# A change to a kernel

A Trainium2 kernel in raw Bass. Each change is traced through the code before it is run; then its result is given, and at the end why.

## The inputs

From the reference program:

~~~python
D_MODEL = 1024
BATCH = 1
SEQ = 256
DEPTH = 2
D_MIX = D_MODEL
SSD_INNER = D_MODEL // 2
SSD_HEAD_DIM = 64
SSD_HEADS = SSD_INNER // SSD_HEAD_DIM
SSD_GROUPS = 2
SSD_HEADS_PER_GROUP = SSD_HEADS // SSD_GROUPS
SSD_STATE = 64
SSD_CONV = 4
SSD_CHUNK = 128
SSD_CONV_DIM = SSD_INNER + 2 * SSD_GROUPS * SSD_STATE
DT_MIN = 0.001
DT_MAX = 0.1
MLA_HEADS = 4
MLA_Q_RANK = D_MODEL // 4
MLA_KV_RANK = D_MODEL // 8
MLA_NOPE = 64
MLA_ROPE = 32
MLA_V = 64
MLA_OUT = MLA_HEADS * MLA_V
MLA_SCALE = (MLA_NOPE + MLA_ROPE) ** -0.5
MLA_Q_BLOCK = 128
ROPE_THETA = 10000.0
GM_GROUPS = 4
GM_GROUP_DIM = 64
GM_WIDTH = GM_GROUPS * GM_GROUP_DIM
GM_CHUNK = 128
IN_SIZES = (SSD_INNER, SSD_INNER, SSD_GROUPS * SSD_STATE, SSD_GROUPS * SSD_STATE, SSD_HEADS,
            MLA_Q_RANK, MLA_KV_RANK, MLA_ROPE, GM_WIDTH, GM_WIDTH)
D_IN = sum(IN_SIZES)
D_FF = 2816
N_EXPERTS = 8
TOP_K = 2
DN_ALPHA = (2 * DEPTH) ** 0.25
DN_BETA = (8 * DEPTH) ** -0.25
LN_EPS = 1e-5
RMS_EPS = 1e-6
def setup_inputs(seed=0):
    out = dict(first_inputs(seed))
    for name, value in second_inputs(seed + 1).items():
        if name != "x":
            out[name + "_2"] = value
    return out
def setup_inputs(seed=0):
    import zlib
    import numpy as np
    out = dict(_drawn_inputs(seed))
    spreads = {}
    factors = {'ssd_conv_b': 3.813,
     'ssd_d': 4.956,
     'ssd_norm_w': 4.964,
     'mla_q_norm': 8.0,
     'mla_kv_norm': 8.0,
     'gm_ln_g': 8.0,
     'gm_ln_b': 8.0,
     'b_mod_2': 3.017,
     'norm_mix_2': 8.0,
     'moba_q_norm_2': 8.0,
     'moba_k_norm_2': 8.0,
     'moba_out_norm_2': 8.0,
     'diff_q_norm_2': 8.0,
     'diff_k_norm_2': 8.0,
     'diff_lambda_2': 4.617,
     'diff_subln_2': 8.0,
     'norm_ffn_2': 7.094}
    for name, (base, spread) in spreads.items():
        noise = np.random.default_rng([zlib.crc32(name.encode()), seed]).standard_normal(out[name].shape)
        drawn = base * np.exp(spread * noise) if base else spread * noise
        out[name] = __import__('jax').numpy.asarray(drawn.astype(out[name].dtype))
    for name, factor in factors.items():
        out[name] = (out[name] * factor).astype(out[name].dtype)
    return out
~~~

## The kernel

This version passes the check below. Parts that the changes do not touch are left out, as marked.

~~~python
from contextlib import ExitStack, nullcontext
import concourse.bass as bass
from concourse import mybir
F32 = mybir.dt.float32
I32 = mybir.dt.int32
F32R = mybir.dt.float32r
KEEP, WIDE = mybir.dt.bfloat16, 256
ALU = mybir.AluOpType
ACT = mybir.ActivationFunctionType
AXX = mybir.AxisListType.X
ALPHA = (2 * 2) ** 0.25
LAM_INIT = [0.2, 0.35550906759096926]
MLA_SCALE = 96 ** -0.5
NEG = -1e30
NS = 6
NH = 3
NG = 3
SLOT = 2048
# ... lines 19 to 21 left out
    def __init__(self, sem, when, by=1):
        self.sem, self.when, self.by, self.n = sem, when, by, 0
# ... lines 24 to 28 left out
    def last(self):
        return self.sem, self.n
class Counting:
    def wait_ge(self, sem, value):
        return self
    def then_inc(self, sem, by):
        return self
# ... lines 36 to 54 left out
        before, self.held[b] = self.held[b], key
# ... lines 56 to 59 left out
def hybrid_kernel(nc, a, out):
    ctx = ExitStack()
    with ctx:
# ... lines 63 to 67 left out
        def spaced(at=AT):
# ... lines 69 to 76 left out
        def signal(name, by=1):
            return Signal(ctx.enter_context(nc.semaphore("s_" + name)), when, by)
        ring, ring_lo = zip(*[sb_over(f"ring{i}", [128, SLOT], f"ring_lo{i}") for i in range(NS)])
# ... lines 80 to 94 left out
        acc = sb("acc", [128, 3072])
# ... lines 96 to 104 left out
        csil = sb("csil", [128, 16])
# ... lines 106 to 135 left out
        bank = [ctx.enter_context(nc.psum_tensor(f"bank{i}", [128, 512], F32)) for i in range(8)]
        Y = [bank[0:2], bank[2:4]]
# ... lines 138 to 175 left out
        ov1 = Y[0][0][:, :].rearrange("p (t h d) -> p t h d", t=2, h=4)
# ... lines 177 to 214 left out
        def half_of(v, half):
            return v[:, 512 * half:512 * half + 512].rearrange("p (t c) -> p t c", t=2)
        def acc_of(j):
            return acc[:, 1024 * j:1024 * j + 1024]
# ... lines 219 to 227 left out
        plan, where = [], {}
        def block(key, *parts):
            where[key] = len(plan)
            plan.append((key, parts))
# ... lines 232 to 235 left out
        def mod_src(m):
            if m < 4:
                return a["ada_w"][m // 2, m % 2]
            return a["w_mod_2"][(m - 4) // 2, :, 3072 * (m % 2):3072 * (m % 2) + 3072]
        def mods(*which):
            return [(("mod", m, j, p), (kview(2, 1024), krows(mod_src(m)[256 * p:256 * p + 256, 1024 * j:1024 * j + 1024])))
# ... lines 242 to 268 left out
        def weave(main, extra, lead=2, tail=1):
            res, e = [], 0
            for i, b in enumerate(main):
                res.append(b)
                upto = min(len(extra), max(0, -(-(i + 1 - lead) * len(extra) // (len(main) - lead - tail))))
                res += extra[e:upto]
                e = upto
            return res
        def put_blocks(blocks):
# ... lines 278 to 283 stand in the diff
            put_blocks(first_win[1 + i:2 + i] + own[i:i + 1] + next_[:n])
            next_ = next_[n:]
        put_blocks(first_win[8:] + next_ + rowblocks(("wout", 0), a["w_out"][0]))
        ON_PE = [("mod", 0, 0, 0), ("mod", 0, 1, 0)] + [("mod", 0, 2, p) for p in range(4)]
        FIRST = {("win", 0, 1280): ("win", 0, 1536), ("ffn", 0, "w1", 0, 0): ("ffn", 0, "w1", 0, 1), ("win", 1, 1280): ("win", 1, 1536),
                 ("win2", 0, 6): ("win2", 0, 7), ("ffn2", 0, "w1", 0, 0): ("ffn2", 0, "w1", 0, 1),
                 ("win2", 1, 6): ("win2", 1, 7), ("ffn2", 1, "w1", 0, 0): ("ffn2", 1, "w1", 0, 1)}
# ... lines 291 to 298 left out
        for l in range(2):
            win2 = [(("win2", l, i), (kview(8, 256), krows(a["w_in_2"][l][:, 256 * i:256 * i + 256]))) for i in WIN2]
            blocks = win2 + rowblocks(("wout2", l), a["w_out_2"][l])
            for i, b in enumerate(blocks):
# ... lines 303 to 305 left out
        split = [key for key, _ in plan if key[0] != "mod" and key not in WHOLE]
        turn_of = {key: i for i, key in enumerate(split)}
# ... lines 308 to 315 left out
        for m in range(8):
            for j in range(3):
# ... lines 318 to 325 left out
                n = where["mod", m, j, 3]
# ... lines 327 to 337 left out
        class Signals:
            def __init__(self, part):
                self.part = part
                self.prod, self.turn, self.small = (signal(f"{part}_{n}") for n in ("prod", "turn", "small"))
                self.hi, self.act = (signal(f"{part}_{n}") for n in ("hi", "act"))
                self.lo, self.vec = (signal(f"{part}_{n}") for n in ("lo", "vec"))
            def all(self):
                return self.prod, self.turn, self.small, self.hi, self.act, self.lo, self.vec
        main, many, few = Signals("main"), Signals("many"), Signals("few")
        s_acc, s_pool, s_drain = signal("acc"), signal("pool"), [signal("drain_" + e) for e in ("pe", "act", "dve")]
# ... lines 348 to 357 stand in the diff
                return main.act.sem, 0
            return when[name]
        def home(s, i):
            return s.part if moe0 + EARLY <= i <= moe1 else "main"
        def used_in(s, i):
            return s.part if moe0 <= i <= moe1 else "main"
        def use_of(s, key):
            return "use", "main" if key in WHOLE else used_in(s, turn_of[key]), key
        def tile_of(i):
            return ring_hi[i % NH], ring_lo[where[split[i]] % NS]
# ... lines 368 to 387 left out
        def tensor_program(pe):
# ... lines 389 to 407 left out
            def busy(n, *free, ps=None):
                ps = ps or Y[0][0]
                for z in free:
                    pe.wait_ge(*at(*z))
                for _ in range(n):
                    pe.matmul(ps[:, :], ones.bitcast(KEEP)[:, 0:128], cst[:, 0:WIDE].bitcast(KEEP), start=True, stop=True)
            def gemv(key):
                _, m, j, p = key
                w, ps = ring[where[key] % NS][:, :].rearrange("p (k c) -> p k c", k=2), Y[0][j]
                R.of_key["sum", m, j] = ps
                pe.wait_ge(*at("c silu"))
                pe.wait_ge(*at("arrived", where[key]))
                for k in range(2):
                    col = 2 * p + k + (0 if m < 4 else 8)
                    for i in range(8):
                        x = pe.matmul(ps[:, 64 * i:64 * i + 64], w[:, k, 128 * i:128 * i + 128], bc(csil[:, col:col + 1], [128, 64]), start=p == 0 and k == 0 and i == 0, stop=False)
                        if i % 4 == 3:
                            busy(1, ps=Y[1][1])
                x.then_inc(*main.prod(("mod used", m, j, p)))
            def first_gate(p):
                key = "mod", 0, 2, p
                w = ring[where[key] % NS][:, :].rearrange("p (k c) -> p k c", k=2)
# ... lines 430 to 433 left out
                pe.wait_ge(*at("arrived", where[key]))
                for k in range(2):
                    for h in range(2):
                        x = pe.matmul(R2.of("gatesum", 0, h)[:, :], bc(csil[:, 2 * p + k:2 * p + k + 1], [128, 128]), w[:, k, 512 * h:512 * h + 512],
                                      start=p == 0 and k == 0, stop=False)
                x.then_inc(*main.prod(("mod used", 0, 2, p)))
                if p == 3:
                    pe.wait_ge(*at("bias", 0, 2))
                    for h in range(2):
                        x = pe.matmul(R2.of("gatesum", 0, h)[:, :], ones, acc_of(2)[:, 512 * h:512 * h + 512], start=False, stop=True)
# ... lines 444 to 451 stand in the diff
                ps = psum("together", m)
                for j in range(2):
                    pe.wait_ge(*at("acc", m, j))
                    for i in range(8):
                        x = pe.matmul(ps[:, 8 * j + i:8 * j + i + 128], sums_at(m, j)[0][:, 128 * i:128 * i + 128], ones, start=True, stop=True)
                x.then_inc(*main.small(("sum", m, 0), ("sum", m, 1)))
            def summed(place):
                for m, j in sums.get(place, []):
# ... lines 460 to 462 left out
                    if j < 2:
                        ps = psum("sum", m, j)
                        pe.wait_ge(*at("acc", m, j))
# ... lines 466 to 468 left out
                    else:
                        pe.wait_ge(*at("acc", m, j))
# ... lines 471 to 474 left out
            def to_features(key, src, ready, steps=range(4), second_half=None, take=psum, fill=0):
                ban = {}
                if fill:
                    ban[steps[0]] = take(*key, steps[0])
                    busy(fill, ps=ban[steps[0]])
                for t in range(2):
                    for name in ready[t]:
                        pe.wait_ge(*at(*name))
                    for kk in steps:
# ... lines 484 to 487 left out
                        for i in range(2):
                            kc = 2 * kk + i
                            x = pe.transpose(ban[kk][:, 256 * i + 128 * t:256 * i + 128 * t + 128], src[:, t, 128 * kc:128 * kc + 128], ident)
# ... lines 491 to 502 left out
            def out_products(name, l, i, t, first, last, steps=range(2)):
                wh, wl = weights(main, name, l, i)
                for k in steps:
                    kc, z = 2 * i + k, slice(128 * t, 128 * t + 128)
                    for h in range(2):
                        c = slice(1024 * k + 512 * h, 1024 * k + 512 * h + 512)
                        x = product(Y[t][h][:, :], hh[:, kc, z], yl[:, kc, z], wh[:, c], wl[:, c], first and k == 0, last and k == 1)
                return x
            def last_blocks(name, l, *blocks):
                for i in blocks:
                    summed(turn_of[name, l, i])
                for t in range(2):
                    for h, i in ([(h, i) for i in blocks for h in range(2)] if t == 0 else [(h, i) for h in range(2) for i in blocks]):
# ... lines 516 to 518 left out
                        for k in range(2):
                            kc, z, c = 2 * i + k, slice(128 * t, 128 * t + 128), slice(1024 * k + 512 * h, 1024 * k + 512 * h + 512)
                            x = product(Y[t][h][:, :], hh[:, kc, z], yl[:, kc, z], wh[:, c], wl[:, c], False, i == blocks[-1] and k == 1)
                        if i == blocks[-1]:
                            x.then_inc(*main.prod(("Y", name, l, t, h), *([("use", "main", (name, l, i))] if t and h else [])))
                        elif t and h:
                            x.then_inc(*main.prod(("use", "main", (name, l, i))))
            def swiglu(s, keys, m, y_free):
                groups, unready = [(key, g) for key in keys for g in range(6)], [0, 1, 2, 3]
                for G, (key, g) in enumerate(groups):
# ... lines 529 to 556 left out
            def first_up(key, m, ban):
                w = ring[where[key] % NS][:, :].rearrange("p (k c) -> p k c", k=4)
                pe.wait_ge(*at("arrived", where[key]))
# ... lines 560 to 566 left out
            def down(s, key, i, tiles, y_free):
# ... lines 568 to 574 left out
                for t in tiles:
                    if t == 0:
                        pe.wait_ge(*at(s.part, *key, "u", g, h))
                    for c in range(2):
                        j, z = 2 * h + c, slice(128 * t, 128 * t + 128)
                        for hf in range(2):
                            w = slice(1024 * c + 512 * hf, 1024 * c + 512 * hf + 512)
                            x = product(Y[t][hf][:, :], fuh[g % 2][:, j, z], ful[g % 2][:, j, z], wh[:, w], wl[:, w], i == 0 and c == 0, i == 10 and c == 1)
# ... lines 583 to 586 left out
            def last_down(s, key):
# ... lines 588 to 590 left out
                def part(t, hf, i):
# ... lines 592 to 595 left out
                    for c in range(2):
                        w = slice(1024 * c + 512 * hf, 1024 * c + 512 * hf + 512)
                        j, z = 2 * h + c, slice(128 * t, 128 * t + 128)
                        x = product(Y[t][hf][:, :], fuh[g % 2][:, j, z], ful[g % 2][:, j, z], wh[:, w], wl[:, w], False, i == 10 and c == 1)
# ... lines 600 to 609 left out
            def attention(A, heads):
                n = len(heads)
                for i in range(n + 3):
# ... lines 613 to 619 left out
                    if 0 <= i - 3 < n:
                        h, P_ = heads[i - 3], Ps[:, (i - 3) % 2, :]
                        if "n" in h:
                            ps = psum(*A, "values", i - 3)
# ... lines 624 to 632 left out
                        x.then_inc(*main.small((*A, "values", i - 3)))
                    if i < n:
                        for c, (q, k) in enumerate(heads[i]["qk"]):
# ... lines 636 to 643 left out
            def mixer1(l, m):
# ... lines 645 to 650 left out
                def first_block():
                    key = "win", l, 1280
                    w = ring[where[key] % NS][:, :].rearrange("p (k c) -> p k c", k=8)
                    ps = psum(*M, "token", 1280)
                    pe.wait_ge(*at("arrived", where[key]))
# ... lines 656 to 682 left out
                def latents_turned():
                    for j, (k0, nk) in enumerate(((0, 2), (2, 1))):
# ... lines 685 to 703 left out
                def heads_turned():
                    for src, nm, ready in ((Qtok, "qT", "roped q"), (Ktok, "kT", "k tokens")):
                        for hp in range(2):
# ... lines 707 to 711 left out
                            for i in range(4):
                                h, t = 2 * hp + i // 2, i % 2
                                x = pe.transpose(ps[0:96, 128 * i:128 * i + 128], src[:, t, h, :], ident)
# ... lines 715 to 769 left out
                def spatial_weights():
                    ps = psum(*M, "ws")
                    pe.wait_ge(*at("ws", l))
                    for g in range(4):
                        x = pe.transpose(ps[:, 128 * g:128 * g + 128], wsr[:, g, :], ident)
                    x.then_inc(*main.turn((*M, "ws turned")))
# ... lines 776 to 783 left out
                def whole_block(i, y_free, first):
                    key = "wout", l, i
                    w = ring[where[key] % NS]
                    pe.wait_ge(*at("arrived", where[key]))
# ... lines 788 to 790 left out
                    for t in range(2):
                        for k in range(2):
                            for h in range(2):
                                c = 1024 * k + 512 * h
                                x = pe.matmul(Y[t][h][:, :], YT[:, 2 * i + k, 128 * t:128 * t + 128], w[:, c:c + 512], start=first and k == 0, stop=False)
# ... lines 796 to 814 left out
                mla = attention((*M, "mla"), mla_heads(l))
                next(mla)
                differences(1)
                next(mla)
                inputs_turned()
                token_block(2048, 168)
                next(mla)
                contents()
                next(mla)
                states()
                token_block(0, 256)
                next(mla)
# ... lines 827 to 829 left out
                next(mla)
                within_chunk(1)
                across_chunks()
                next(mla)
                spatial()
                late = [[(*M, "mla"), (*M, "gated")]] * 2
                to_features((*M, "yT"), YK, late, range(2, 4), fill=6)
                whole_block(2, [(*M, "mla")] + [("free", *key) for key in R2.held if key], True)
# ... lines 838 to 841 left out
            def mixer2(l, m):
                M = ("m2", l)
                fresh = [True]
                def first_project():
                    key = "win2", l, 6
                    w = ring[where[key] % NS][:, :].rearrange("p (k c) -> p k c", k=8)
                    ps = psum2(*M, "proj", 6)
                    pe.wait_ge(*at("arrived", where[key]))
# ... lines 850 to 880 left out
                def last_part(t, h, i):
# ... lines 882 to 884 left out
                    for k in range(2):
                        kc, z, c = 2 * i + k, slice(128 * t, 128 * t + 128), slice(1024 * k + 512 * h, 1024 * k + 512 * h + 512)
                        x = product(Y[t][h][:, :], hh[:, kc, z], yl[:, kc, z], wh[:, c], wl[:, c], False, i == 1 and k == 1)
                    names = [("use", "main", ("wout2", l, i))] if t and h else []
                    if i == 1:
                        names.append(("Y", "wout2", l, t, h))
# ... lines 891 to 912 left out
                if l == 0:
                    busy(12)
# ... lines 915 to 970 left out
            def gather_first(half):
                ps = psum("gather", 0, half)
                if half == 0:
                    pe.wait_ge(*at("few", "S", 0))
                for k in range(4):
                    kc = 4 * half + k
                    for t in range(2):
                        x = pe.matmul(ps[:, 128 * k:128 * k + 128], XN[:, t, 128 * kc:128 * kc + 128], ga_F[:, 0, t, 1, :], start=t == 0, stop=t == 1)
                x.then_inc(*main.small(("few", "gathered", 0, half)))
# ... lines 980 to 982 left out
            def moe_picked():
# ... lines 984 to 1026 left out
                def down(G):
# ... lines 1028 to 1031 left out
                    for i in results_of(g):
                        wh, wl = weights(s, "moe", e, "w2", i)
                        pe.wait_ge(*at("few", "uT", G))
                        for c in range(2):
                            z = slice(512 * (G % 2) + 256 * (i % 2) + 128 * c, 512 * (G % 2) + 256 * (i % 2) + 128 * c + 128)
                            for h in range(2):
                                w = slice(1024 * c + 512 * h, 1024 * c + 512 * h + 512)
                                x = product(Y[e % 2][h][:, :], uhf[:, z], ulf[:, z], wh[:, w], wl[:, w], i == 0 and c == 0, i == 10 and c == 1)
# ... lines 1040 to 1071 left out
                busy(4)
# ... lines 1073 to 1076 left out
            x.then_inc(*main.turn(("c turned",)))
            busy(11, ps=Y[1][1])
            gemv(ON_PE[0])
            pe.wait_ge(*at("pD rows"))
            x = pe.transpose(Y[1][0][:, 0:80], prmD[0:80, :], ident[0:80, 0:80])
            x.then_inc(*main.turn(("pD turned",)))
            to_features(("h", 0), XN, [[("xn", 0, 0)], [("xn", 0, 1)]])
# ... lines 1084 to 1090 stand in the diff
            pe.wait_ge(*at("pD"))
            pe.transpose(Y[1][0][:, 128:210], prmA[0:82, :], ident[0:82, 0:82])
            x = pe.transpose(Y[1][0][:, 256:292], prmB[0:36, :], ident[0:36, 0:36])
            x.then_inc(*main.turn(("pA turned",), ("pB turned",)))
            busy(3, ps=Y[1][1])
            mixer1(0, 0)
            summed((0, "end"))
            together(1)
            to_features(("h", 1), XN, [[("xn", 1, 0)], [("xn", 1, 1, 0)]], second_half=("xn", 1, 1, 1))
            busy(2, ("r", 0, 0, 0))
# ... lines 1101 to 1104 left out
            busy(2, ("r", 1, 0, 0))
# ... lines 1106 to 1109 left out
            busy(2, ("r", 2, 0, 0))
# ... lines 1111 to 1132 left out
            for l in range(2):
# ... lines 1134 to 1136 left out
                else:
                    summed((m, "start"))
                    busy(14)
                    busy(14, ("ln", 4, 1, "var"))
                    busy(14, ("x", 4, 0, 1))
                to_features(("h", m), XN, [[("n", m, 0)], [("n", m, 1, 0)]], second_half=("n", m, 1, 1))
                busy(2, *([("r", 5, 0, 0)] if l else []))
# ... lines 1144 to 1147 left out
                busy(2, ("r", m, 0, 0))
# ... lines 1149 to 1167 left out
        def sums_of(A, i, c):
            if A[-1] == "diff":
                return stat(4, *A, "sum", i)[:, 2 * c:2 * c + 2]
            n = 4 if A[-1] == "mla" else 8
            return stat(2 * n, *A, "sums").rearrange("p (t h) -> p t h", t=2)[:, :, i]
        def scalar_program(act):
            done, roots = [0], {}
            def high_halves(s, upto):
                while done[0] <= upto:
                    i = done[0]
                    n = where[split[i]]
                    act.wait_ge(*at("arrived", n))
# ... lines 1180 to 1186 left out
                    act.activation(ring_hi[i % NH][:, 0:z], ring[n % NS][:, 0:z], ACT.Copy).then_inc(*s.hi(("hi", home(s, i), i)))
# ... lines 1188 to 1264 left out
            def swiglu(s, *keys):
                groups = [(key, g) for key in keys for g in range(6)]
                for G, (key, g) in enumerate(groups):
# ... lines 1268 to 1294 left out
            def attention(A, heads, scale):
                n = len(heads)
                for i in range(n + 3):
# ... lines 1298 to 1301 left out
                    if 0 <= i - 3 < n and "lam" in heads[i - 3]:
                        act.wait_ge(*main.act.last())
                        act.wait_ge(*at(*A, "values", i - 3))
                        ps, r, ss = R.of(*A, "values", i - 3), stat(4, *A, "r", i - 3), stat(8, *A, "ss")
# ... lines 1306 to 1309 left out
                        x.then_inc(*main.act((*A, "o", i - 3), ("free", *A, "values", i - 3)))
# ... lines 1311 to 1320 left out
            def mixer1(l, m):
# ... lines 1322 to 1362 left out
                def latents_turned():
                    for j, (k0, nk) in enumerate(((0, 2), (2, 1))):
# ... lines 1365 to 1455 left out
                mla = attention((*M, "mla"), mla_heads(l), MLA_SCALE)
                next(mla)
                block(1792)
                differences(1)
                next(mla)
                inputs_turned()
                token_block(2048, 168)
                next(mla)
                contents()
                next(mla)
# ... lines 1466 to 1469 left out
                next(mla)
# ... lines 1471 to 1474 left out
                next(mla)
                next(mla)
# ... lines 1477 to 1484 left out
            def mixer2(l, m):
# ... lines 1486 to 1516 left out
                def half_squares(half):
                    act.wait_ge(*at(*M, "moba", "o", 4 * half + 3))
                    act.activation(half_of(XNf[:, 0:1024], half), YK[:, :, 256 * half:256 * half + 256], ACT.Square).then_inc(*main.act((*M, "moba squares", half)))
# ... lines 1520 to 1588 left out
            def first_rows():
# ... lines 1590 to 1594 left out
                for half in range(2):
                    if half:
                        act.wait_ge(*at("few", "hg", 0, 3))
                    z = slice(4 * half, 4 * half + 4)
                    act.activation(hgh[0][:, z, :], hg[0][:, z, :], ACT.Copy).then_inc(*main.act(("few", "hgh", 0, half)))
            def moe_all():
                swiglu(many, *[("moe", e) for e in range(8)])
            def moe_picked():
                s = few
                def rows_of(p, q, es):
                    ps = R.of("gather", p, q)
                    act.wait_ge(*at("few", "gathered", p, q))
                    for n, e in enumerate(es):
# ... lines 1608 to 1613 left out
                def high_rows(e, half):
                    z = slice(4 * half, 4 * half + 4)
                    for q in (2 * half, 2 * half + 1):
                        act.wait_ge(*at("few", "hg", e, q))
                    act.activation(hgh[e % 3][:, z, :], hg[e % 3][:, z, :], ACT.Copy).then_inc(*s.act(("few", "hgh", e, half)))
# ... lines 1619 to 1623 left out
                def results(e):
# ... lines 1625 to 1627 left out
                    for h in range(2):
                        z = slice(512 * h, 512 * h + 512)
                        act.activation(yh[:, z], Y[e % 2][h][:, :], ACT.Copy).then_inc(*s.act(("few", "yh", e, h)))
# ... lines 1631 to 1636 left out
                def group(G):
# ... lines 1638 to 1653 left out
                    if g == 0 and e % 2 and e < 7:
                        for half in range(2):
                            high_rows(e + 1, half)
# ... lines 1657 to 1679 left out
            def rows(tile, landed, r0, src):
                act.dma_start(tile[r0:r0 + src.shape[0], 0:src.shape[1]], src).then_inc(*landed)
# ... lines 1682 to 1686 left out
            act.activation(csil[:, :], R.of("c")[:, 0:16], ACT.Silu).then_inc(*main.act(("c silu",), ("free", "c")))
# ... lines 1688 to 1753 left out
        def vector_program(dve):
            vec = main.vec
            done, mods_left = [0], [key for key, _ in plan if key[0] == "mod" and key not in ON_PE]
            begins = {key[1:3]: key for key in reversed(mods_left)}
            def settled():
                dve.wait_ge(*vec.last())
            def gemv(key):
                _, m, j, p = key
                w, v = ring[where[key] % NS][:, :].rearrange("p (k c) -> p k c", k=2), sums_at(m, j)[0]
                if key == begins[m, j]:
# ... lines 1764 to 1769 stand in the diff
                    if key != begins[m, j] or k:
# ... lines 1771 to 1776 stand in the diff
                if j == 0:
                    dve.tensor_copy(cols[:, 0, 0:8], ps).then_inc(*vec(("cols", 0, 0)))
                    return
                dve.scalar_tensor_tensor(lnc[:, :], ps, 1.0, pD[:, 8:16], ALU.add, ALU.mult).then_inc(*vec())
                settled()
                dve.tensor_tensor(cols[:, 0, 0:8], cols[:, 0, 0:8], lnc[:, :], ALU.add)
                dve.scalar_tensor_tensor(cols[:, 0, 8:16], ps, 1.0, pD[:, 0:8], ALU.add, ALU.mult).then_inc(*vec(("cols", 0, 1)))
            def summed(place):
                for m, j in sums.get(place, []):
                    while ("mod", m, j, 3) in mods_left:
# ... lines 1787 to 1795 left out
            def together(m):
                for j in range(2):
                    while ("mod", m, j, 3) in mods_left:
# ... lines 1799 to 1816 left out
            def low_halves(s, upto):
                while done[0] <= upto:
                    i = done[0]
                    n = where[split[i]]
                    while mods_left and where[mods_left[0]] < n:
# ... lines 1822 to 1825 left out
                    dve.tensor_tensor(ring_lo[n % NS][:, 0:z], ring[n % NS][:, 0:z], hi, ALU.subtract).then_inc(*s.lo(("lo", home(s, i), i)))
                    done[0] += 1
            def caught_up(*key):
                while mods_left and where[mods_left[0]] < where[key]:
# ... lines 1830 to 1835 left out
            def statistics(i, t, h, src, ready):
                dve.wait_ge(*at(*ready))
                dve.bn_stats(stat(12, "ln bs", i, t)[:, 6 * h:6 * h + 6], src[:, t, 512 * h:512 * h + 512]).then_inc(*vec())
# ... lines 1839 to 1851 left out
            def normalized(i, t, src):
                mv = root_of(i, t)
                for h in range(2):
                    c = slice(512 * h, 512 * h + 512)
                    dve.tensor_scalar(XN[:, t, c], src[:, t, c], mv[:, t, 0:1], mv[:, t, 1:2], ALU.subtract, ALU.mult).then_inc(
# ... lines 1857 to 1928 left out
            def sums_in(t, h):
                return Y[t][h][:, :]
            def swiglu(s, *keys):
                groups = [(key, g) for key in keys for g in range(6)]
                for G, (key, g) in enumerate(groups):
# ... lines 1934 to 1968 left out
            def kept(e):
                for t in range(2):
                    for h in range(2):
                        dve.wait_ge(*at("many", "moe", e, "result", t, h) if e == 7 else at("many", "moe", e, "down", 10, t))
                        c, sc = slice(512 * h, 512 * h + 512), comb[:, t, e:e + 1]
                        if e == 0:
                            x = dve.tensor_scalar(YK[:, t, c], Y[t][h][:, :], sc, None, ALU.mult)
                        else:
                            dve.wait_ge(*at("many", e - 1, "kept", t, h))
                            x = dve.scalar_tensor_tensor(YK[:, t, c], Y[t][h][:, :], sc, YK[:, t, c], ALU.mult, ALU.add)
                        x.then_inc(*many.vec(("many", e, "kept", t, h)))
            def attention(A, heads, scale):
                n = len(heads)
                sums_of(A, 0, 0)
                for i in range(n + 3):
# ... lines 1984 to 1999 left out
                    if 0 <= i - 3 < n and A[-1] == "moba":
                        r, h = sums_of(A, i - 3, 0), heads[i - 3]
                        dve.wait_ge(*at(*A, "values", i - 3))
                        dve.reciprocal(r, r).then_inc(*vec())
                        settled()
                        dve.tensor_tensor(h["dst"], R.of(*A, "values", i - 3)[:, 0:128].rearrange("p (t d) -> p t d", t=2), bc(r.unsqueeze(2), [128, 2, 64]), ALU.mult).then_inc(
                            *vec((*A, "o", i - 3), ("free", *A, "values", i - 3)))
# ... lines 2007 to 2025 left out
            def mixer1(l, m):
# ... lines 2027 to 2110 left out
                def gates():
# ... lines 2112 to 2119 left out
                    dve.wait_ge(*at("ws", l))
# ... lines 2121 to 2123 left out
                def attended():
                    r = stat(8, *M, "mla", "sums").rearrange("p (t h) -> p t h", t=2)
                    dve.wait_ge(*at(*M, "mla", "values", 3))
                    dve.reciprocal(stat(8, *M, "mla", "sums"), stat(8, *M, "mla", "sums")).then_inc(*vec())
                    settled()
                    dve.tensor_tensor(YK[:, :, 512:768].rearrange("p t (h d) -> p t h d", h=4), ov1, bc(r.unsqueeze(3), [128, 2, 4, 64]), ALU.mult).then_inc(
                        *vec((*M, "mla")))
# ... lines 2131 to 2136 left out
                def spatial_weights():
                    dve.wait_ge(*at(*M, "ws turned"))
                    dve.tensor_tensor(wsT[:, :, :], R.of(*M, "ws")[:, :].rearrange("p (g t) -> p g t", g=4), bc(tri.unsqueeze(1), [128, 4, 128]), ALU.mult).then_inc(
                        *vec((*M, "wsT"), ("free", *M, "ws")))
# ... lines 2141 to 2197 left out
                def next_modulation():
                    if mods_left and where[mods_left[0]] < where["wout", l, 2]:
# ... lines 2200 to 2220 left out
                mla = attention((*M, "mla"), mla_heads(l), MLA_SCALE)
                next(mla)
                differences(1)
                next(mla)
                if mods_left and where[mods_left[0]] < where["win", l, 0]:
# ... lines 2226 to 2228 left out
                next(mla)
                decayed(0)
                next(mla)
# ... lines 2232 to 2235 left out
                next(mla)
# ... lines 2237 to 2242 left out
                next(mla)
                chunk_outputs(1)
                next(mla)
# ... lines 2246 to 2254 left out
            def mixer2(l, m):
# ... lines 2256 to 2291 left out
                def half_sums(half):
                    ss = stat(8, *M, "moba ss", half)
                    dve.wait_ge(*at(*M, "moba squares", half))
                    dve.tensor_reduce(ss.rearrange("p (t h) -> p t h", t=2), half_of(XNf[:, 0:1024], half).rearrange("p t (h d) -> p t h d", h=4), AXX, ALU.add).then_inc(*vec())
                    settled()
                    dve.tensor_scalar(ss, ss, 1.0 / 64, 1e-6, ALU.mult, ALU.add).then_inc(*vec((*M, "moba", half, "var")))
                def half_normed(half):
                    ss = stat(8, *M, "moba ss", half)
                    dve.wait_ge(*at(*M, "moba", half, "sd"))
                    dve.reciprocal(ss, ss).then_inc(*vec())
                    settled()
                    y4 = YK[:, :, 256 * half:256 * half + 256].rearrange("p t (h d) -> p t h d", h=4)
                    dve.tensor_tensor(y4, y4, bc(ss.rearrange("p (t h) -> p t h", t=2).unsqueeze(3), [128, 2, 4, 64]), ALU.mult).then_inc(*vec((*M, "moba", half)))
# ... lines 2305 to 2315 left out
                def evac(dst, src):
                    return dve.tensor_scalar(dst, src, pB[:, 18 * l + 17:18 * l + 18], 1.0 - LAM_INIT[l], ALU.mult, ALU.mult)
# ... lines 2318 to 2427 left out
            def first_rows():
# ... lines 2429 to 2433 left out
                for half in range(2):
                    z = slice(4 * half, 4 * half + 4)
                    dve.wait_ge(*at("few", "hgh", 0, half))
                    dve.tensor_tensor(hgl[0][:, z, :], hg[0][:, z, :], hgh[0][:, z, :].bitcast(F32), ALU.subtract).then_inc(*vec(("few", "hg", 0, "low", half)))
# ... lines 2438 to 2459 left out
            def moe_picked():
# ... lines 2461 to 2470 left out
                def rows_of(p, q, es):
                    dve.wait_ge(*at("few", "gathered", p, q))
                    ps = R.of("gather", p, q)
                    for n, e in enumerate(es):
# ... lines 2475 to 2480 left out
                def low_rows(e, half):
                    z = slice(4 * half, 4 * half + 4)
                    dve.wait_ge(*at("few", "hgh", e, half))
                    dve.tensor_tensor(hgl[e % 3][:, z, :], hg[e % 3][:, z, :], hgh[e % 3][:, z, :].bitcast(F32), ALU.subtract).then_inc(*s.vec(("few", "hg", e, "low", half)))
                def results(e):
                    for h in range(2):
                        z = slice(512 * h, 512 * h + 512)
                        dve.wait_ge(*at("few", "yh", e, h))
                        dve.tensor_tensor(ylo[:, z], Y[e % 2][h][:, :], yh[:, z].bitcast(F32), ALU.subtract).then_inc(*s.vec(("few", "y", e, h)))
# ... lines 2490 to 2495 left out
                def group(G):
# ... lines 2497 to 2527 left out
                    if g == 1 and e % 2 and e < 7:
                        for half in range(2):
                            low_rows(e + 1, half)
# ... lines 2531 to 2559 left out
                def last_results():
                    dve.wait_ge(*at("few", "scattered", 6, 1, 1))
                    dve.wait_ge(*at("few", "down", 47))
                    for h in range(2):
                        z = slice(512 * h, 512 * h + 512)
                        dve.tensor_tensor(yg[:, z], Y[1][h][:, :], gate[0][:, z], ALU.mult).then_inc(*s.vec(("few", "y", 7, h)))
# ... lines 2566 to 2586 left out
            parameters("pD", pD, Y[1][0][:, 0:80])
# ... lines 2588 to 2592 left out
            parameters("pA", pA, Y[1][0][:, 128:210])
            parameters("pB", pB, Y[1][0][:, 256:292])
            mixer1(0, 0)
            summed((0, "end"))
            boundary(0, sums_in, lambda t, h: [("Y", "wout", 0, t, h)])
# ... lines 2598 to 2606 left out
            boundary(2, sums_in, lambda t, h: [("Y", "wout", 1, t, h)])
# ... lines 2608 to 2615 left out
            begun, summed_up = done[0], (list(mods_left), s_acc.n)
# ... lines 2617 to 2621 left out
            mods_left[:], s_acc.n = summed_up
# ... lines 2623 to 2628 left out
            for l in range(2):
# ... lines 2630 to 2640 left out
                rms_boundary(m, sums_in, lambda t, h: [("Y", "wout2", l, t, h)])
# ... lines 2642 to 2650 left out
        def gpsimd_program(pool):
            def row(dst, src, landed):
                pool.dma_start(dst, src.partition_broadcast(128)).then_inc(*landed)
            def bias(m, *js):
                for j in js:
# ... lines 2656 to 2658 left out
                    elif m:
                        pool.wait_ge(*at("Y", "wout" if m == 2 else "wout2", 0, 1, 1))
                    landed = s_bias["own" if m not in (2, 6) or m == 2 and j == 2 else "yt" if m == 2 else "qk", j]
                    pool.memset(v, 0.0).then_inc(*s_pool())
                    pool.wait_ge(*s_pool.last())
                    src = a["ada_b"][m // 2, m % 2] if m < 4 else a["b_mod_2"][(m - 4) // 2, 3072 * (m % 2):3072 * (m % 2) + 3072]
                    pool.dma_start(v[0:1, :], src[1024 * j:1024 * j + 1024].rearrange("(o n) -> o n", o=1)).then_inc(*landed(("bias", m, j)))
            def ln_rows(i, rows, g, b):
                landed = s_rows["YK" if rows is YK else "QK" if rows is rows1 else "YT"]
                row(rows[:, 0, :], g, landed())
                row(rows[:, 1, :], b, landed(("ln rows", i)))
            def spatial_rows(l):
                row(gmr[:, 0, :], a["gm_ln_g"][l], s_ws())
                row(gmr[:, 1, :], a["gm_ln_b"][l], s_ws())
                pool.dma_start(wsr[:, :, :], a["gm_w_s"][l].rearrange("g t s -> t g s")).then_inc(*s_ws(("ws", l)))
            def latent_weights(l):
                pool.dma_start(mlaw[:, 0:768].rearrange("p (k c) -> p k c", k=2), krows(a["mla_w_qb"][l])).then_inc(*s_mla())
                pool.dma_start(mlaw[:, 768:1280], a["mla_w_kvb"][l]).then_inc(*s_mla(("mlaw", l)))
# ... lines 2677 to 2728 left out
            def after_mixer1(l):
# ... lines 2730 to 2732 left out
                pool.wait_ge(*at("Y", "wout", l, 1, 1))
# ... lines 2734 to 2738 left out
            pool.wait_ge(*at("arrived", 1))
            pool.dma_start(pos[:, :], a["positions_2"][0].rearrange("(t p) -> p t", p=128), allow_slow_non_contiguous=True).then_inc(*s_ang())
            for l in range(2):
                row(dlam[:, l, :], a["diff_lambda_2"][l].rearrange("j d -> (j d)"), s_ang(("angles' rows",)))
            angles()
            pool.wait_ge(*at("arrived", where["mod", 0, 1, 3]))
            ln_rows(0, rows1, a["ln0_g"], a["ln0_b"])
            for l in range(2):
                row(small[:, l, 0:8], a["ssd_dt_bias"][l], s_sm())
                row(small[:, l, 8:16], a["ssd_a_log"][l], s_sm())
                row(small[:, l, 16:24], a["ssd_d"][l], s_sm())
                for j, nm in enumerate(("moba_q_norm_2", "moba_k_norm_2", "diff_q_norm_2", "diff_k_norm_2")):
                    row(nrm[:, l, j, :], a[nm][l], s_sm())
            pool.dma_start(rtr[:, :, :], krows(a["moe_router"][0])).then_inc(*s_sm(("small",), ("router rows",)))
# ... lines 2753 to 2762 left out
            pool.wait_ge(*at("m1", 0, "ws turned"))
# ... lines 2764 to 2775 left out
            bias(7, 0, 1, 2)
        def sync_program(sp):
            def load(s, n):
                key, parts = plan[n]
                if n >= NS:
                    old = plan[n - NS][0]
                    if old[0] == "mod":
# ... lines 2783 to 2790 stand in the diff
            for n in range(NS):
                load(main, n)
            def rows(tile, landed, r0, src):
                sp.dma_start(tile[r0:r0 + src.shape[0], 0:src.shape[1]], src).then_inc(*landed)
            for l in range(2):
                b0 = 41 * l
                for j in range(4):
# ... lines 2798 to 2803 left out
            for n in range(NS, first):
                load(main, n)
            sp.wait_ge(*at("flag"))
            v = sp.value_load(flag[0:1, 0:1], min_val=0, max_val=256)
            counts = [z.n for z in s_ring]
            with sp.If(v > 128):
                for n in range(first, last + 1):
                    load(many, n)
            for z, n in zip(s_ring, counts):
                z.n = n
            with sp.Else():
# ... lines 2815 to 2818 left out
            for t in range(2):
                for h in range(2):
                    c = slice(512 * h, 512 * h + 512)
                    sp.wait_ge(*at("r", 7, t, h))
                    sp.dma_start(out[0, 128 * t:128 * t + 128, c], X[:, t, c]).then_inc(*s_out(("out", t, h)))
            sp.wait_ge(*s_out.last())
# ... lines 2825 to 2855 left out
def _constants():
# ... lines 2857 to 2861 left out
    diag = np.where(j <= i, 0.0, NEG)
    c[:, C_MASK:C_MASK + 128] = diag
    c[:, C_MASK + 256:C_MASK + 384] = diag
    c[:, C_SM:C_SM + 128] = np.where(i <= j, 0.0, NEG)
# ... lines 2866 to 2889 left out
~~~

## The check

Each version is built for the chip and then run in the instruction-level simulator with its race detector on. The run must end, and the outputs must be finite and agree with the reference within bounds. A version can fail by a data race, a semaphore race, a deadlock, NaN or inf, wrong values, a read of memory that it has not written, or a refusal by the build. The simulator fills memory that was never written with NaN and refuses most reads of bytes that still belong to an earlier tile.

## Change 1, to the kernel above

~~~diff
--- before.py
+++ after.py
@@ -278,6 +278,8 @@
             for b in blocks:
                 block(*b)
         first_mods, first_win = mods((0, 0), (0, 1)), win_blocks(0)
+        LAST = "mod", 0, 1, 3
+        first_mods[-1] = (LAST, *((lambda t, k=k: t[:, 1024 * k:1024 * k + 1024], mod_src(0)[768 + 128 * k:896 + 128 * k, 1024:2048]) for k in range(2)))
         put_blocks(first_mods + first_win[:1])
         own, next_ = mods((0, 2)), mods((1, 0), (1, 1))
         for i, n in enumerate((0, 1, 1, 1, 1, 2, 0)):
@@ -348,10 +350,10 @@
         s_ring = [signal(f"ring{i}", 16) for i in range(NS)]
         s_c2, s_cst, s_x, s_pa, s_pb, s_pd, s_sm, s_ang = (signal(n, 16) for n in ("c2", "cst", "x", "pa", "pb", "pd", "sm", "ang"))
         s_rows = {"YK": signal("rows_yk", 16), "YT": signal("rows_yt", 16), "QK": signal("rows_qk", 16)}
-        s_ws, s_mla, s_out = signal("ws", 16), signal("mla", 16), signal("out", 16)
+        s_ws, s_mla, s_out, s_half = signal("ws", 16), signal("mla", 16), signal("out", 16), signal("half", 16)
         s_bias = {(name, j): signal(f"bias_{name}{j}", 16) for name in ("own", "yt", "qk") for j in range(3)}
         signals = [*main.all(), *many.all(), *few.all(), s_acc, s_pool, *s_drain, *s_ring, s_c2, s_cst, s_x, s_pa, s_pb, s_pd,
-                   s_sm, s_ang, *s_rows.values(), s_ws, s_mla, s_out, *s_bias.values()]
+                   s_sm, s_ang, *s_rows.values(), s_ws, s_mla, s_out, s_half, *s_bias.values()]
         counting = [True]
         def at(*name):
             if counting[0]:
@@ -444,8 +446,9 @@
                         x.then_inc(*main.small(("gatesum", 0, h), ("sum", 0, 2)))
             def first_sum(j):
                 ps, v = Y[0][j], acc_of(j)
-                pe.wait_ge(*at("acc", 0, j))
                 for i in range(8):
+                    if i % 4 == 0:
+                        pe.wait_ge(*at("acc", 0, j, *([i // 4] if j else [])))
                     x = pe.matmul(ps[:, 64 * i:64 * i + 64], v[:, 128 * i:128 * i + 128], ones[:, 0:64], start=False, stop=i == 7)
                 x.then_inc(*main.small(("sum", 0, j)))
             def together(m):
@@ -1084,7 +1087,7 @@
             busy(24, ps=Y[1][1])
             gemv(ON_PE[1])
             first_sum(0)
-            busy(28, ps=Y[1][1])
+            busy(21, ps=Y[1][1])
             first_sum(1)
             pe.wait_ge(*at("pA rows"))
             pe.wait_ge(*at("pB rows"))
@@ -1764,6 +1767,9 @@
                     dve.wait_ge(*at("bias", m, j))
                     if m == 0 and j == 0:
                         dve.wait_ge(*at("c silu"))
+                if key == LAST:
+                    last_gemv(w, v)
+                    return
                 dve.wait_ge(*at("arrived", where[key]))
                 for k in range(2):
                     col = 2 * p + k + (0 if m < 4 else 8)
@@ -1771,6 +1777,16 @@
                         dve.wait_ge(*s_acc.last())
                     x = dve.scalar_tensor_tensor(v, w[:, k, :], csil[:, col:col + 1], v, ALU.mult, ALU.add)
                     x.then_inc(*s_acc(("mod used", m, j, p), ("acc", m, j)))
+            def last_gemv(w, v):
+                dve.wait_ge(*at("arrived", where[LAST], 0))
+                dve.wait_ge(*s_acc.last())
+                dve.scalar_tensor_tensor(v, w[:, 0, :], csil[:, 6:7], v, ALU.mult, ALU.add).then_inc(*s_acc())
+                dve.wait_ge(*at("arrived", where[LAST]))
+                dve.wait_ge(*s_acc.last())
+                for h in range(2):
+                    c = slice(512 * h, 512 * h + 512)
+                    x = dve.scalar_tensor_tensor(v[:, c], w[:, 1, c], csil[:, 7:8], v[:, c], ALU.mult, ALU.add)
+                    x.then_inc(*s_acc(("acc", 0, 1, h), *([("mod used", 0, 1, 3), ("acc", 0, 1)] if h else [])))
             def first_columns(j):
                 dve.wait_ge(*at("sum", 0, j))
                 ps = Y[0][j][:, 0:512:64]
@@ -2783,8 +2799,10 @@
                         sp.wait_ge(*at("mod used", *old[1:]))
                     else:
                         sp.wait_ge(*at(*use_of(s, old)))
-                for view, src in parts:
-                    sp.dma_start(view(ring[n % NS]), src).then_inc(*s_ring[n % NS](("arrived", n)))
+                for view, src in parts[:-1]:
+                    sp.dma_start(view(ring[n % NS]), src).then_inc(*s_half(("arrived", n, 0)))
+                view, src = parts[-1]
+                sp.dma_start(view(ring[n % NS]), src).then_inc(*s_ring[n % NS](("arrived", n)))
             first, last = where["moe", 0, "w1", 0, 0] + NS, where["moe", 7, "w2", 10] + NS
             sp.dma_start(cst[:, :], a["cst"]).then_inc(*s_cst(("cst",)))
             sp.dma_start(X[:, :, :], a["x"][0].rearrange("(t p) n -> p t n", p=128)).then_inc(*s_x(("x",)))
~~~

### Trace

1. Hunks in order.
 - Plan: the last entry of `first_mods` becomes `(LAST, part0, part1)`, with views `t[:, 0:1024]` and `t[:, 1024:2048]` of a ring slot.
 - Signals: new `s_half` (by 16), also added to `signals`.
 - `first_sum`: waits at i = 0 and i = 4. For j = 1 they name `("acc", 0, 1, 0)` and `("acc", 0, 1, 1)`.
 - PE: `busy(28)` becomes `busy(21)` on `Y[1][1]`.
 - DVE `gemv`: an early exit to `last_gemv` for `LAST`.
 - `last_gemv`: three operations on ring slot, csil columns 6 and 7, and acc columns 1024 to 2047.
 - SP `load`: all parts but the last signal `s_half`; the last signals `s_ring[n % NS]`.

2. Plan entry. `block(*b)` takes `key, *parts`, and the new entry unpacks to a key and two (view, src) pairs. `k=k` binds each lambda. `mods` returns a list, so item assignment is legal. Is the replaced entry really ("mod", 0, 1, 3)? The tail of the comprehension is left out. The argument order (0,0),(0,1) with p innermost would give eight entries ending there. A different order would drop another key, and this cannot be checked on the page.

3. Source rows. The old source was `[256 * p:256 * p + 256, 1024 * j:...]` with p = 3, j = 1: rows 768 to 1023, columns 1024 to 2047. The new parts are rows 768:896 for k = 0 and 896:1024 for k = 1, same columns. Does half k pair with csil column 6 + k? In `gemv`, col = 2*3 + k = 6, 7, and each column holds 128 consecutive features if `krows` is k-major. The definition of `krows` is left out, but `to_features` cuts features as `128 * kc:128 * kc + 128`, the same order. Each transfer is [128, 1024], with contiguous rows and inside the 2048-column slot. The values match.

4. SP waits and slot reuse. If LAST is plan entry 7, its slot is 7 % 6 = 1. `load` first waits for plan[1]'s "mod used", then issues part 0 and part 1, both after that wait. Entry 13 reuses slot 1 after `("mod used", 0, 1, 3)`. That name is set only on the h = 1 operation, the last reader of the slot. Could the h = 0 operation or the k = 0 operation still be reading then? DVE is strict FIFO and increments on completion, so the s_acc value at h = 1 stands for all three. Part 0's own write was finished before DVE passed `at("arrived", where[LAST], 0)`, so the later load is ordered after both DMAs.

5. Semaphore meaning. The Trainium skill, on DMA, says each in-flight transfer sharing a semaphore can fill another's count. Here the two halves use different semaphores: part 0 `s_half`, part 1 `s_ring[1]`. The ring semaphore still gains 16 for this entry, as when it had one part. Is s_half shared by another in-flight load? Only by an entry with two or more parts.

6. Do other entries have several parts? This is the sharp question. With a two-part entry elsewhere, its readers wait for `("arrived", n)`, now raised by the last part only, and name nothing that part 0 raises. Printed entries: `mods` has one pair, `win2` has one pair, and `rowblocks` is not shown. The "win" entries view 8 x 256 = 2048 columns, except the one of 168, which views 8 x 168 = 1344. `first_up` views 4 x 512 = 2048. w2 and wout slots use two rows of 1024 columns. Each is one strided view of the slot, so one part suffices. The "win" tail 2048 + 168 = 2216 = D_IN is one slice of one matrix. The defining lines for "win", "ffn" and "moe" are left out, so this stays the residual doubt; nothing printed shows a second multi-part entry. For one-part entries `parts[:-1]` is empty and the load is unchanged.

7. Counting pass and branches. `at` returns a dummy while counting. Afterwards `when` must hold ("arrived", where[LAST], 0), and the sync program records it. `s_half` is in `signals`, the list holding every other counter, so whatever treatment that list gets covers it. Around `sp.If` only `s_ring` counts are restored. With one-part MoE entries s_half.n stays 16, so this is harmless.

8. DVE operations. `gemv(LAST)`: is key equal to `begins[0, 1]`? ("mod",0,1,0) is in ON_PE, so the beginning is p = 1. The bias wait was done there, and the "c silu" wait at j = 0. `last_gemv` waits for part 0 and the last s_acc (k = 1 of p = 2), then writes v over all 1024 columns and increments s_acc to, say, N. It then waits for part 1 and N: this closes the read-after-write of v, which the DVE page says the automatic per-op DRAIN does not close. h = 0 reads and writes v[:, 0:512], giving N+1; h = 1 handles 512:1024, giving N+2. No wait stands between them. Is one needed? Their outputs are disjoint, both read only v as of N, and each is in-place over its own columns. The operands v, w and the [128,1] csil scalar are the kinds the old operation used, and all start at partition 0. No hang condition arises.

9. PE reader. For j = 1, i = 0 to 3 read v columns 0:512 after s_acc >= N+1; i = 4 to 7 read 512:1024 after N+2. Could N+1 be met by another increment? s_acc is incremented by DVE in queue order only: the PE versions of "mod used" go on `main.prod`. So N+1 means h = 0 finished, and the concurrent h = 1 write touches columns 512 and up only. The split at i // 4 agrees with 128 * 4 = 512. For j = 0 the name is `("acc", 0, 0)` both times, and the second wait is redundant.

10. Other users of "acc", 0, 1. The three-part name is still set, at N+2. `first_columns(1)` waits for `("sum", 0, 1)`, set after i = 7, so acc is fully read by then.

11. PSUM. `first_sum(1)` pauses between i = 3 and i = 4 with its group open in bank 1 (`Y[0][1]`). Does anything clear that bank meanwhile? PE runs nothing between, and DVE's `first_columns(0)` reads `Y[0][0]`, bank 0. All these matmuls have start=False on bits left by `gemv(ON_PE[1])`. `busy` writes `Y[1][1]`, bank 3; seven fewer dummy matmuls change no read value.

12. Pool. `pool.wait_ge(*at("arrived", where["mod", 0, 1, 3]))` now names part 1's increment only. What follows is `ln_rows(0, rows1, ...)`, which shows no access to the ring, so this change exposes nothing printed.

13. Names. `LAST` lives in the kernel scope and is distinct from `last`. `last_gemv` is defined inside `vector_program` before any call can be reached. One extra semaphore brings this list to about 56, of the 256 on the core, of which some are reserved.

14. Weighing. No certain fault was found. The riskiest new access is PE's read of acc columns 1024 to 1535 while DVE writes 1536 to 2047; the `("acc", 0, 1, h)` increments with matching 512-column slices close it. The remaining risk is an unseen multi-part plan entry, whose readers would wait on the last part's semaphore only. The forecast is a pass.

Verdict before the run: it passes the check (chance of passing: 84 in 100).

### Result

The version passed the check. It also gave the right result on a Trainium2 chip.

## Why change 1 passed

A near version failed with a semaphore race:

~~~text
SemaphoreRace: DVE (I-5966) waits for semaphore $127 s_ring1 >= 32, which can be met by SP (I-95) (incremented it to 32) and also by SP (I-96) (incremented it to 48): on hardware the wait may pass after either.
~~~

From that version to this one:

~~~diff
--- before.py
+++ after.py
@@ -351,8 +351,8 @@
         s_c2, s_cst, s_x, s_pa, s_pb, s_pd, s_sm, s_ang = (signal(n, 16) for n in ("c2", "cst", "x", "pa", "pb", "pd", "sm", "ang"))
         s_rows = {"YK": signal("rows_yk", 16), "YT": signal("rows_yt", 16), "QK": signal("rows_qk", 16)}
-        s_ws, s_mla, s_out = signal("ws", 16), signal("mla", 16), signal("out", 16)
+        s_ws, s_mla, s_out, s_half = signal("ws", 16), signal("mla", 16), signal("out", 16), signal("half", 16)
         s_bias = {(name, j): signal(f"bias_{name}{j}", 16) for name in ("own", "yt", "qk") for j in range(3)}
         signals = [*main.all(), *many.all(), *few.all(), s_acc, s_pool, *s_drain, *s_ring, s_c2, s_cst, s_x, s_pa, s_pb, s_pd,
-                   s_sm, s_ang, *s_rows.values(), s_ws, s_mla, s_out, *s_bias.values()]
+                   s_sm, s_ang, *s_rows.values(), s_ws, s_mla, s_out, s_half, *s_bias.values()]
         counting = [True]
         def at(*name):
@@ -1782,5 +1782,5 @@
                 dve.wait_ge(*s_acc.last())
                 dve.scalar_tensor_tensor(v, w[:, 0, :], csil[:, 6:7], v, ALU.mult, ALU.add).then_inc(*s_acc())
-                dve.wait_ge(*at("arrived", where[LAST], 1))
+                dve.wait_ge(*at("arrived", where[LAST]))
                 dve.wait_ge(*s_acc.last())
                 for h in range(2):
@@ -2800,6 +2800,8 @@
                     else:
                         sp.wait_ge(*at(*use_of(s, old)))
-                for k, (view, src) in enumerate(parts):
-                    sp.dma_start(view(ring[n % NS]), src).then_inc(*s_ring[n % NS](("arrived", n), ("arrived", n, k)))
+                for view, src in parts[:-1]:
+                    sp.dma_start(view(ring[n % NS]), src).then_inc(*s_half(("arrived", n, 0)))
+                view, src = parts[-1]
+                sp.dma_start(view(ring[n % NS]), src).then_inc(*s_ring[n % NS](("arrived", n)))
             first, last = where["moe", 0, "w1", 0, 0] + NS, where["moe", 7, "w2", 10] + NS
             sp.dma_start(cst[:, :], a["cst"]).then_inc(*s_cst(("cst",)))
~~~

The easiest place to break is the wait before the first half of `LAST`. SP issues two DMAs into one ring slot with no wait between them. DVE must start on `w[:, 0, :]` once the first has landed.

In the near version both DMAs raised `s_ring[n % NS]`. The message puts the DVE wait at `s_ring1 >= 32` and says I-95 (to 32) and I-96 (to 48) can each meet it. Entry 1 gave 16, so `LAST`, entry 7 in slot 1, gave 32 and 48. The DMA page supports this for the chip: engines finish independently, and the later DMA's early completions can fill the count while the first half is incomplete. No chip run of the near version is shown.

Here the parts in `parts[:-1]` raise `s_half(("arrived", n, 0))` and only the last raises the ring semaphore. So `at("arrived", where[LAST], 0)` can be met by the first half alone, and `at("arrived", where[LAST])` by the second alone, after entry 1's 16.

The split result is safe too. `s_acc` is raised by DVE's strict FIFO, and PE's waits name `("acc", 0, 1, 0)` and `("acc", 0, 1, 1)`, matching the 512-column slices of `acc`. The rule comes from the message and the DMA page. This version passed the simulator and, separately, gave the right result on a chip.

The trace in hindsight. The forecast was right. Step 5 decided it: separate semaphores for the two halves, with the filling of shared counts named as the hazard. Step 9 closed the `acc` halves. Step 14 ranked PE's split read of `acc` as the riskiest access, while the near run shows the danger at the two DMAs that step 5 had closed. Step 2 (order of `mods`), step 3 (`krows`) and step 6 (other entries having one part) rested on left-out lines. The passing run leaves no sign of a dropped key, wrong rows or a reader racing an unseen first part, and the message's `s_ring1` with 32 and 48 agrees with entry 7 in slot 1.

To carry over. When one load is split into two DMAs so that a reader can start on the first part, check that the first part's wait is on a semaphore that the second DMA, in flight at the same time, does not increment.
